# Output projection of the even layer moved to the linked quad schedule with alternating PSUM banks, and reordered sums of squares in the final norm

A Trainium2 kernel in Tile, reviewed for correctness before it was run.

## The reference

~~~python
import jax, jax.numpy as jnp
from jax import lax
import numpy as np
D_MODEL = 1024
BATCH = 1
SEQ = 1024
DEPTH = 2
GRID_W = 64
CTX_LEN = 256
W_CONV = D_MODEL
W_LRU = D_MODEL
W_EVEN = W_CONV + W_LRU
N_LRU_HEADS = 8
LRU_HEAD_DIM = W_LRU // N_LRU_HEADS
CONV_WIDTH = 31
CONV_PAD = (15, 15)
SHORT_CONV_WIDTH = 4
SHORT_CONV_PAD = (2, 1)
LRU_C = 8.0
W_POOL = 2 * D_MODEL
POOL_WINDOWS = (2, 4, 8, 16)
N_POOL_GROUPS = len(POOL_WINDOWS)
POOL_GROUP_DIM = W_POOL // N_POOL_GROUPS
N_EVEN = (DEPTH + 1) // 2
N_ODD = DEPTH // 2
RMS_EPS = 1e-6
LN_EPS = 1e-5
kernel_name = "hybrid_conv_rglru_pool_prefix_dit"
def rmsnorm(x, g):
    xf = x.astype(jnp.float32)
    y = xf * lax.rsqrt(jnp.mean(xf * xf, axis=-1, keepdims=True) + RMS_EPS)
    return (y * g.astype(jnp.float32)).astype(x.dtype)
def layernorm(x, g, b):
    xf = x.astype(jnp.float32)
    mu = jnp.mean(xf, axis=-1, keepdims=True)
    var = jnp.mean(jnp.square(xf - mu), axis=-1, keepdims=True)
    y = (xf - mu) * lax.rsqrt(var + LN_EPS) * g.astype(jnp.float32) + b.astype(jnp.float32)
    return y.astype(x.dtype)
def modulate(h, shift, scale):
    return h * (1 + scale) + shift
def depthwise_conv(u, w, b, pad):
    y = lax.conv_general_dilated(
        u, w[:, None, :].astype(u.dtype), window_strides=(1,), padding=(pad,),
        dimension_numbers=("NWC", "WIO", "NWC"), feature_group_count=u.shape[-1])
    return y + b.astype(u.dtype)
def conformer_conv(va, vg, p):
    u = va * jax.nn.sigmoid(vg)
    u = depthwise_conv(u, p["conv_w"], p["conv_b"], CONV_PAD)
    return jax.nn.silu(layernorm(u, p["ln_g"], p["ln_b"]))
def lru_coeffs(u2, p):
    bn, n = u2.shape[0], u2.shape[1]
    uf = u2.astype(jnp.float32)
    uh = uf.reshape(bn, n, 2, N_LRU_HEADS, LRU_HEAD_DIM)
    gr = jnp.einsum("bnkhi,khij->bnkhj", uh, p["w_r"].astype(jnp.float32)).reshape(bn, n, 2, W_LRU)
    gi = jnp.einsum("bnkhi,khij->bnkhj", uh, p["w_i"].astype(jnp.float32)).reshape(bn, n, 2, W_LRU)
    r = jax.nn.sigmoid(gr + p["b_r"].astype(jnp.float32))
    i = jax.nn.sigmoid(gi + p["b_i"].astype(jnp.float32))
    log_a = -LRU_C * r * jax.nn.softplus(-p["lam"].astype(jnp.float32))
    a = jnp.exp(log_a)
    bx = jnp.sqrt(-jnp.expm1(2.0 * log_a)) * (i * uf)
    return a, bx
def lru_scan(a, bx, h0, with_outputs):
    def step(h, ab):
        at, bt = ab
        h = at * h + bt
        return h, (h if with_outputs else None)
    hT, hs = lax.scan(step, h0, (jnp.swapaxes(a, 0, 1), jnp.swapaxes(bx, 0, 1)))
    return hT, hs
def rglru_branch(xb, p, h0, with_outputs):
    u = depthwise_conv(xb, p["sconv_w"], p["sconv_b"], SHORT_CONV_PAD)
    u2 = jnp.stack([u, u[:, ::-1]], axis=2)
    a, bx = lru_coeffs(u2, p)
    hT, hs = lru_scan(a, bx, h0, with_outputs)
    if not with_outputs:
        return None, hT
    y = hs[:, :, 0] + hs[::-1, :, 1]
    return jnp.swapaxes(y, 0, 1).astype(xb.dtype), hT
def even_mixer(h, h0, p):
    z = h @ p["w_in"]
    va, vg, ga, xb, gb = jnp.split(
        z, [W_CONV, 2 * W_CONV, 3 * W_CONV, 3 * W_CONV + W_LRU], axis=-1)
    y_a = conformer_conv(va, vg, p) * jax.nn.silu(ga)
    y_b, hT = rglru_branch(xb, p, h0, True)
    y_b = y_b * jax.nn.silu(gb)
    return jnp.concatenate([y_a, y_b], axis=-1) @ p["w_out"], hT
def multiscale_pool(u):
    n = u.shape[1]
    uf = u.astype(jnp.float32)
    s = jnp.pad(jnp.cumsum(uf, axis=1), ((0, 0), (1, 0), (0, 0)))
    t = jnp.arange(n)
    parts = []
    for g, w in enumerate(POOL_WINDOWS):
        lo = jnp.clip(t - w // 2, 0, n)
        hi = jnp.clip(t + w // 2, 0, n)
        sg = s[:, :, g * POOL_GROUP_DIM:(g + 1) * POOL_GROUP_DIM]
        cnt = (hi - lo).astype(jnp.float32)[None, :, None]
        parts.append((sg[:, hi] - sg[:, lo]) / cnt)
    return (jnp.concatenate(parts, axis=-1) - uf).astype(u.dtype)
def odd_mixer(h, p, on_grid):
    bn, n = h.shape[0], h.shape[1]
    z = h @ p["w_in"]
    u, g = jnp.split(z, [W_POOL], axis=-1)
    if on_grid:
        rows = n // GRID_W
        d = multiscale_pool(u.reshape(bn * rows, GRID_W, W_POOL)).reshape(bn, n, W_POOL)
    else:
        d = multiscale_pool(u)
    d = d.reshape(bn, n, N_POOL_GROUPS, POOL_GROUP_DIM)
    y = jnp.einsum("bngi,gij->bngj", d, p["w_grp"]).reshape(bn, n, W_POOL) * p["scale"]
    return (y * jax.nn.silu(g)) @ p["w_out"]
def setup_inputs(seed: int = 0) -> dict:
    key = jax.random.key(seed)
    ks = jax.random.split(key, 32)
    f32 = jnp.float32
    def nrm(k, shape, s):
        return s * jax.random.normal(k, shape, f32)
    ua = jax.random.uniform(ks[20], (N_EVEN, 2, W_LRU), f32, 0.9, 0.999)
    pa = ua ** (1.0 / LRU_C)
    lam = jnp.log(pa) - jnp.log1p(-pa)
    return {
        "x": nrm(ks[0], (BATCH, SEQ, D_MODEL), 1.0),
        "c": nrm(ks[1], (BATCH, D_MODEL), 1.0),
        "ctx": nrm(ks[2], (BATCH, CTX_LEN, D_MODEL), 1.0),
        "c_ctx": nrm(ks[3], (D_MODEL,), 1.0),
        "norm_g": 1.0 + nrm(ks[4], (DEPTH, D_MODEL), 0.1),
        "mod_w": nrm(ks[5], (DEPTH, D_MODEL, 3 * D_MODEL), 0.5 * D_MODEL ** -0.5),
        "mod_b": nrm(ks[6], (DEPTH, 3 * D_MODEL), 0.02),
        "ev_w_in": nrm(ks[7], (N_EVEN, D_MODEL, 3 * W_CONV + 2 * W_LRU), D_MODEL ** -0.5),
        "ev_conv_w": nrm(ks[8], (N_EVEN, CONV_WIDTH, W_CONV), CONV_WIDTH ** -0.5),
        "ev_conv_b": nrm(ks[9], (N_EVEN, W_CONV), 0.02),
        "ev_ln_g": 1.0 + nrm(ks[10], (N_EVEN, W_CONV), 0.1),
        "ev_ln_b": nrm(ks[11], (N_EVEN, W_CONV), 0.02),
        "ev_sconv_w": nrm(ks[12], (N_EVEN, SHORT_CONV_WIDTH, W_LRU), SHORT_CONV_WIDTH ** -0.5),
        "ev_sconv_b": nrm(ks[13], (N_EVEN, W_LRU), 0.02),
        "ev_w_r": nrm(ks[14], (N_EVEN, 2, N_LRU_HEADS, LRU_HEAD_DIM, LRU_HEAD_DIM), LRU_HEAD_DIM ** -0.5),
        "ev_b_r": nrm(ks[15], (N_EVEN, 2, W_LRU), 0.02),
        "ev_w_i": nrm(ks[16], (N_EVEN, 2, N_LRU_HEADS, LRU_HEAD_DIM, LRU_HEAD_DIM), LRU_HEAD_DIM ** -0.5),
        "ev_b_i": nrm(ks[17], (N_EVEN, 2, W_LRU), 0.02),
        "ev_lam": lam,
        "ev_w_out": nrm(ks[18], (N_EVEN, W_EVEN, D_MODEL), W_EVEN ** -0.5),
        "od_w_in": nrm(ks[21], (N_ODD, D_MODEL, 2 * W_POOL), D_MODEL ** -0.5),
        "od_w_grp": nrm(ks[22], (N_ODD, N_POOL_GROUPS, POOL_GROUP_DIM, POOL_GROUP_DIM), POOL_GROUP_DIM ** -0.5),
        "od_scale": 1.0 + nrm(ks[23], (N_ODD, W_POOL), 0.1),
        "od_w_out": nrm(ks[24], (N_ODD, W_POOL, D_MODEL), W_POOL ** -0.5),
        "final_g": 1.0 + nrm(ks[25], (D_MODEL,), 0.1),
    }
def reference(x, c, ctx, c_ctx, norm_g, mod_w, mod_b,
              ev_w_in, ev_conv_w, ev_conv_b, ev_ln_g, ev_ln_b, ev_sconv_w, ev_sconv_b,
              ev_w_r, ev_b_r, ev_w_i, ev_b_i, ev_lam, ev_w_out,
              od_w_in, od_w_grp, od_scale, od_w_out, final_g):
    bn = x.shape[0]
    sc = jax.nn.silu(c)
    scc = jax.nn.silu(c_ctx)
    for l in range(DEPTH):
        ctx_out_needed = any(j % 2 == 0 for j in range(l + 1, DEPTH))
        shift, scale, gate = jnp.split(sc @ mod_w[l] + mod_b[l], 3, axis=-1)
        hx = modulate(rmsnorm(x, norm_g[l]), shift[:, None], scale[:, None])
        if ctx_out_needed or l % 2 == 0:
            shift_c, scale_c, gate_c = jnp.split(scc @ mod_w[l] + mod_b[l], 3, axis=-1)
            hc = modulate(rmsnorm(ctx, norm_g[l]), shift_c, scale_c)
        j = l // 2
        if l % 2 == 0:
            pe = {"w_in": ev_w_in[j], "conv_w": ev_conv_w[j], "conv_b": ev_conv_b[j],
                  "ln_g": ev_ln_g[j], "ln_b": ev_ln_b[j], "sconv_w": ev_sconv_w[j],
                  "sconv_b": ev_sconv_b[j], "w_r": ev_w_r[j], "b_r": ev_b_r[j],
                  "w_i": ev_w_i[j], "b_i": ev_b_i[j], "lam": ev_lam[j], "w_out": ev_w_out[j]}
            h0 = jnp.zeros((bn, 2, W_LRU), jnp.float32)
            if ctx_out_needed:
                out_c, h_ctx = even_mixer(hc, h0, pe)
            else:
                xb_c = hc @ pe["w_in"][:, 3 * W_CONV:3 * W_CONV + W_LRU]
                _, h_ctx = rglru_branch(xb_c, pe, h0, False)
            out_x, _ = even_mixer(hx, h_ctx, pe)
        else:
            po = {"w_in": od_w_in[j], "w_grp": od_w_grp[j], "scale": od_scale[j], "w_out": od_w_out[j]}
            if ctx_out_needed:
                out_c = odd_mixer(hc, po, False)
            out_x = odd_mixer(hx, po, True)
        x = x + gate[:, None] * out_x
        if ctx_out_needed:
            ctx = ctx + gate_c * out_c
    return rmsnorm(x, final_g)
_drawn_inputs = setup_inputs
def setup_inputs(seed=0):
    import zlib
    import numpy as np
    out = dict(_drawn_inputs(seed))
    spreads = {}
    factors = {'ctx': 9.584,
     'ev_conv_b': 8.0,
     'ev_ln_g': 6.256,
     'ev_ln_b': 32.485,
     'ev_b_r': 51.438,
     'ev_b_i': 25.016,
     'od_scale': 3.492}
    for name, (base, spread) in spreads.items():
        noise = np.random.default_rng([zlib.crc32(name.encode()), seed]).standard_normal(out[name].shape)
        drawn = base * np.exp(spread * noise) if base else spread * noise
        out[name] = __import__('jax').numpy.asarray(drawn.astype(out[name].dtype))
    for name, factor in factors.items():
        out[name] = (out[name] * factor).astype(out[name].dtype)
    return out
~~~

## The kernel before

This version passed the check below.

Parts that the change does not touch are left out, as marked.

~~~python
from contextlib import ExitStack, nullcontext
import numpy as np
import concourse.bass as bass
import concourse.tile as tile
from concourse import mybir
from concourse._compat import with_exitstack
F32 = mybir.dt.float32
F32R = mybir.dt.float32r
AF = mybir.ActivationFunctionType
ALU = mybir.AluOpType
PSUM = bass.MemoryType.PSUM
P = 128
S = 1024
C = 256
E = C + S
D = 1024
KT = D // P
H = 512
HALF = (slice(0, H), slice(H, S))
ROW = 64
GROUPS = (1, 3, 2, 0)
WINDOWS = tuple(2 << g for g in GROUPS)
PADW = 8
PW = ROW + 2 * PADW
NR = H // ROW
O_CONVW = 0
O_CONVB = O_CONVW + KT * 31
O_LNG = O_CONVB + KT
O_L4 = O_LNG + KT
O_SCW = O_L4 + KT
O_SCB = O_SCW + KT * 4
O_BR = O_SCB + KT
O_BI = O_BR + 2 * KT
O_LAM = O_BI + 2 * KT
O_NG = O_LAM + 2 * KT
O_MB = O_NG + 2 * KT
O_OS = O_MB + 2 * 3 * KT
O_FG = O_OS + 2 * KT
N_SM = O_FG + KT
BOPS = ("b11", "t1", "t2", "b21", "t3", "b22", "t4")
@with_exitstack
def body(ctx, tc, xT, ctxT, cc, ccol, modT, modW, win, gw, wout, wu, grp, wg, wo1, small, edge, ident, outT):
    nc = tc.nc
    mult, add, sub = ALU.mult, ALU.add, ALU.subtract
    base = ctx.enter_context(tc.tile_pool(name="base", bufs=1))
    dpool = ctx.enter_context(tc.tile_pool(name="dpool", bufs=16))
    xpool = ctx.enter_context(tc.tile_pool(name="xpool", bufs=KT))
    wpool = ctx.enter_context(tc.tile_pool(name="wpool", bufs=2))
    tpool = ctx.enter_context(tc.tile_pool(name="tpool", bufs=4))
    apool = ctx.enter_context(tc.tile_pool(name="apool", bufs=2))
    pm = ctx.enter_context(tc.tile_pool(name="pm", bufs=4, space=PSUM))
    pc = ctx.enter_context(tc.tile_pool(name="pc", bufs=1, space=PSUM))
    dram = ctx.enter_context(tc.tile_pool(name="dram", bufs=1, space=bass.MemoryType.DRAM))
    wfold = [dram.tile([4, P, KT, P], F32, tag=f"wfold{g}", name=f"wfold{g}") for g in range(4)]
    yb_raw = [dram.tile([P, S], F32, tag=f"yb_raw{j}", name=f"yb_raw{j}") for j in range(KT)]
    y_raw = [{n: dram.tile([P, 2 * S], F32, tag=f"y_{n}_{p}", name=f"y_{n}_{p}") for n in BOPS} for p in range(2)]
    x1_part = [dram.tile([P, S], F32, tag=f"x1_part{j}", name=f"x1_part{j}") for j in range(KT)]
    def dtile(name, dt=F32):
        return dpool.tile([P, S], dt, tag="d", name=name)
    def xtile(name, dt=F32):
        return xpool.tile([P, S], dt, tag="x", name=name)
    def ttile(name):
        return tpool.tile([P, H], F32, tag="t", name=name)
    def atile(name):
        return apool.tile([P, NR * PW], F32, tag="acc", name=name)
    def psum(name):
        return pm.tile([P, H], F32, tag="mm", name=name)
    def wide(name):
        return pc.tile([P, S], F32, tag="xb", name=name)
    def banks(name, n):
# ... lines 71 to 73 left out
        return [pc.tile([P, H], F32, tag=f"c{i}", name=f"{name}_{i}") for i in range(2)]
    def split(src, hi, lo, eng):
        return (nc.scalar.copy(hi, src),
                eng.tensor_tensor(out=lo, in0=src, in1=hi.bitcast(F32), op=sub))
    def held(after):
        return tc.issue_after(after.ins) if after is not None else nullcontext()
    def split_held(src, hi, lo, eng, low):
# ... lines 81 to 83 left out
    class Written:
        def __init__(self, eng):
            self.eng, self.last = eng, None
        def __getattr__(self, name):
            def run(*args, **kw):
                with ExitStack() as octx:
                    if self.last is not None:
# ... lines 91 to 102 left out
    pe = [None]
    def mm(*args, **kw):
        with ExitStack() as pctx:
            if pe[0] is not None:
# ... lines 107 to 110 left out
    def wload(src, name, eng, n=D, out=None):
        raw = wpool.tile([P, n], F32, tag="wr", name=f"wr_{name}")
        load(raw, src)
        if out is None:
            hi = wpool.tile([P, n], F32R, tag="wh", name=f"wh_{name}")
            lo = wpool.tile([P, n], F32R, tag="wl", name=f"wl_{name}")
# ... lines 117 to 132 left out
    sm = base.tile([P, N_SM], F32, name="sm")
    eg = base.tile([P, 4 * 16], F32, name="eg")
    def col(o, n=1):
        return sm[:, o : o + n]
    ones = base.tile([P, P], F32, name="ones")
    nc.vector.memset(ones, 1.0 / D)
    ones_r = base.tile([P, P], F32R, name="ones_r")
    nc.vector.tensor_copy(out=ones_r, in_=ones)
    eps_r = base.tile([P, 1], F32, name="eps_r")
    nc.vector.memset(eps_r, 1e-6)
    eps_l = base.tile([P, 1], F32, name="eps_l")
    nc.vector.memset(eps_l, 1e-5)
    tiny = base.tile([P, 1], F32, name="tiny")
    nc.vector.memset(tiny, 1e-34)
    NL = 2 * KT
    lam = col(O_LAM, NL)
    chalf = base.tile([P, NL], F32, name="chalf")
    cneg = base.tile([P, NL], F32, name="cneg")
    sa = base.tile([P, NL], F32, name="sa")
    sb = base.tile([P, NL], F32, name="sb")
    sz = base.tile([P, NL], F32, name="sz")
# ... lines 154 to 172 left out
    def row_sums(ms, accs, mm):
        for q in range(2):
            for i in range(4):
                c = (2 * i + q) % 4 * P
                mm(ms[32 * i : 32 * i + 32, q * P : (q + 1) * P], ones[:, :32], accs[i // 2][:, c : c + P],
                   start=True, stop=True, skip_group_check=True)
    def row_spread(rx, sel, parts, mm):
        for i in range(4):
            for t in range(2):
# ... lines 182 to 187 left out
    m0 = base.tile([P, 2, 3 * KT], F32, name="m0")
    a0 = base.tile([P, 2, KT], F32, name="a0")
    m1 = base.tile([P, 1, 3 * KT], F32, name="m1")
    a1 = base.tile([P, 1, KT], F32, name="a1")
# ... lines 192 to 230 left out
    EVAC = 1000
    ctpool = tc.alloc_tile_pool(name="ctpool", bufs=4)
    cpool = tc.alloc_tile_pool(name="cpool", bufs=1)
    def ctile(name, dt):
        return ctpool.tile([P, D], dt, tag="ct", name=name)
    cL = cpool.tile([P, D], F32, name="cL")
    with ExitStack() as sctx:
        fpool = sctx.enter_context(tc.tile_pool(name="fpool", bufs=5))
        gpool = sctx.enter_context(tc.tile_pool(name="gpool", bufs=7))
        spool = sctx.enter_context(tc.tile_pool(name="spool", bufs=1))
        A, V = Written(nc.scalar), Written(nc.vector)
        acc = [atile("ssq0"), atile("ssq1")]
        accc = spool.tile([P, C], F32, name="ssqc")
        ccv = spool.tile([P, KT, 2], F32, name="ccv")
        cpad = spool.tile([P, KT, 32], F32, name="cpad")
        V.memset(cpad, 0.0)
        sel = tpool.tile([P, H], F32R, tag="t", name="sel")
# ... lines 248 to 253 left out
        def g_load(n, part=slice(0, D)):
            if n not in gs:
                raws["g", n] = dtile(f"graw_{n}")
                gs[n] = [gpool.tile([P, D], F32R, tag="g", name=f"{v}_{n}") for v in ("gh", "gl")]
            load(raws["g", n][:, part], grp[n // 2, n % 2][:, part])
        def w_load(n, src=None):
            raws[n] = wpool.tile([P, D], F32, tag="wr", name=f"wr_{n}")
            load(raws[n], wu[n // 4, n % 4] if src is None else src)
        def w_tiles(n):
            if n not in ws:
                ws[n] = [wpool.tile([P, D], F32R, tag=v, name=f"{v}_{n}") for v in ("wh", "wl")]
# ... lines 265 to 284 left out
        def fold_copy(n, s):
            if s == 0:
                outs[n] = fpool.tile([P, S], F32, tag="fo", name=f"fo_{n}").rearrange("p (m s c) -> p m s c", s=2, c=P)
# ... lines 288 to 421 left out
        parts = tpool.tile([P, 2, 2 * P], F32R, tag="t", name="hl_x")
# ... lines 423 to 564 left out
    def gate_dot(m, raw):
        vec(nc.vector.scalar_tensor_tensor, out=raw, in0=raw, scalar=1.0, in1=cL,
            op0=mult, op1=mult, accum_out=m0[:, 0, m : m + 1])
    def on(eng, f, *args, **kw):
        with ExitStack() as octx:
            if eng in last:
                octx.enter_context(tc.issue_after(last[eng].ins))
            last[eng] = f(*args, **kw)
        return last[eng]
    def act(*args, **kw):
        return on("act", nc.scalar.activation, *args, **kw)
    def cast(dst, src):
        return on("act", nc.scalar.copy, dst, src)
    def gp(*args, **kw):
        return on("pool", nc.gpsimd.tensor_tensor, *args, **kw)
    def mm3_fixed(ps, w, xs, cols):
# ... lines 581 to 591 left out
    def raw_load(src, name):
        raw = wpool.tile([P, D], F32, tag="wr", name=f"wr_{name}")
        nc.sync.dma_start(raw, src)
        return raw
    def raw_split(raw, name):
        hi = wpool.tile([P, D], F32R, tag="wh", name=f"wh_{name}")
        lo = wpool.tile([P, D], F32R, tag="wl", name=f"wl_{name}")
# ... lines 599 to 602 left out
    NT = 15
    wsum = base.tile([P, KT, NT], F32, name="wsum")
    taps = col(O_CONVW, KT * 31).rearrange("p (j k) -> p j k", k=31)
    nc.vector.tensor_tensor(out=wsum, in0=taps[:, :, 0 : 2 * NT : 2], in1=taps[:, :, 1 : 2 * NT : 2], op=add)
    edges = base.tile([P, KT], F32, name="edges")
    edge_junk = base.tile([P, 8], F32, name="edge_junk")
# ... lines 609 to 659 left out
    NSPREAD = 5
# ... lines 661 to 693 left out
    with ExitStack() as actx:
        upool = actx.enter_context(tc.tile_pool(name="upool", bufs=4, reuse_waits="tile"))
        lpool = actx.enter_context(tc.tile_pool(name="lpool", bufs=1))
        L = [lpool.tile([P, E], F32, tag=f"l{i}", name=f"l{i}") for i in range(6)]
        def utile(name, dt=F32):
            return upool.tile([P, E], dt, tag="u", name=name)
# ... lines 700 to 761 left out
        for j in range(KT):
# ... lines 763 to 769 left out
            if state is None:
                ctx_split()
                decay_exp()
                wva = [wpool.tile([P, D], F32R, tag=v, name=f"{v}_va0") for v in ("wh", "wl")]
# ... lines 774 to 798 left out
            gwh, gwl = [tpool.tile([P, H], F32R, tag="t", name=f"w{n}_gw{j}") for n in "hl"]
            raw = wpool.tile([P, H], F32, tag="wr", name=f"wr_gw{j}")
# ... lines 801 to 903 left out
        hi = wpool.tile([P, D], F32R, tag="wh", name="wh_gb4")
        lo = wpool.tile([P, D], F32R, tag="wl", name="wl_gb4")
# ... lines 906 to 913 left out
    vpool = ctx.enter_context(tc.tile_pool(name="vpool", bufs=2, reuse_waits="tile"))
    d2pool = ctx.enter_context(tc.tile_pool(name="d2pool", bufs=16, reuse_waits="tile"))
    def d2tile(name, dt=F32):
        return d2pool.tile([P, S], dt, tag="d2", name=name)
    hpool = ctx.enter_context(tc.tile_pool(name="hpool", bufs=1))
    m1p = hpool.tile([P, 2 * KT, 2], F32, name="m1p")
    cH = hpool.tile([P, H], F32, tag="cH", name="cH")
    def vtile(name):
        return vpool.tile([P, H], F32, tag="v", name=name)
    KH = KT // 2
    def operand(ops, name, alloc, x):
# ... lines 925 to 927 left out
        ops[name] = halves(hi), halves(lo)
    def split_op(ops, name, i, src):
        hi, lo = ops[name]
        return split(src, hi[i], lo[i], nc.vector)
    def block_sums(b11, b12, b21, b22, t3, eng, whole=True):
        eng.tensor_tensor(out=t3, in0=b22, in1=b12, op=sub)
        eng.tensor_tensor(out=b12, in0=b12, in1=b11, op=sub)
# ... lines 935 to 938 left out
    loaded, parted, subbed = [None], [], [None]
    def wquad(*args, mid=None, **kw):
        ops = {}
        for _ in wquad_steps(ops, *args, **kw):
# ... lines 943 to 945 left out
    def wquad_steps(ops, src, name, ring, late=False, hold=None):
        raw = []
        for i in range(2):
            r = wpool.tile([P, D], F32, tag="wr", name=f"wr_{name}_{i}")
# ... lines 950 to 976 left out
        if not late:
            ops[4] = op(a22, 4)
    def prod(ps, w, op, first, last):
        xh, xl = op
        for k in range(KH):
# ... lines 982 to 987 left out
        return mm
    def quad(w, name, ops, put, ahead=None, tied=False, mid=None, pend=None):
        p1, p2, p3, p4, p5, p6, p7 = w
        a, c, b = psum(f"qa_{name}"), psum(f"qc_{name}"), psum(f"qb_{name}")
# ... lines 992 to 1028 left out
    ended_ = [None]
    def keep_part(parts, name, i, x):
        parts[i] = ttile(f"s{i}_{name}")
        kept_[0] = nc.scalar.copy(parts[i], x)
    kept_ = [None]
    def wr_tile(name):
        return wpool.tile([P, D], F32, tag="wr", name=name)
# ... lines 1036 to 1076 left out
    def mean_parts(acc_, name):
        hi, lo = [tpool.tile([P, H], F32R, tag="t", name=f"{n}_{name}") for n in ("mh", "ml")]
        cast(hi, acc_)
        vec(nc.vector.tensor_tensor, out=lo, in0=acc_, in1=hi.bitcast(F32), op=sub)
        return hi, lo
    def mean(ps, parts):
        for n, v in enumerate(parts):
            on("pe", nc.tensor.matmul, ps, ones_r, v, start=(n == 0), stop=(n == 1))
    def ln_mean(h, parts):
        lnmu[h], lnsq[h] = banks(f"mu{h}", h)
        mean(lnmu[h], parts)
# ... lines 1088 to 1100 left out
    lnrt, lnr = {}, {}
    def ln_root(h, parts):
        ps, lnr[h] = banks(f"ms_ln{h}", h)
        mean(ps, parts)
# ... lines 1105 to 1154 left out
    def ga_evict(j, h):
        v = us[j][:, HALF[h]]
        vec(nc.vector.tensor_tensor, out=v, in0=v, in1=gaps[j, h], op=mult)
    for n, j in enumerate((0, KH)):
        for h in range(2):
            ga_product(j, gws[2 * KT + n], h)
            if (n, h) == (0, 1):
                ln_root(1, lnparts)
    for h in range(2):
        ga_silu(0, h)
        ln_scale(h)
        for j in (0, KH, 1, KH + 1, 2, KH + 2, 3, KH + 3):
            ln_silu(j, h)
        ga_evict(0, h)
    for h in range(2):
        ga_silu(KH, h)
        ga_evict(KH, h)
    fixed[0] = False
    def mod_halves():
        for q in range(2):
            load_c(0, cH, HALF[q])
            for k in range(KT):
                for n in (k, KT + k):
                    raw = ttile(f"mod1_{n}_{q}")
                    nc.sync.dma_start(raw, modT[1, n, :, HALF[q]])
                    nc.vector.scalar_tensor_tensor(out=raw, in0=raw, scalar=1.0, in1=cH, op0=mult, op1=mult,
                                                   accum_out=m1p[:, n, q : q + 1])
# ... lines 1182 to 1190 left out
    def ring_w(name):
        nonlocal ring_n
        tag = ("wh", "wl", "d", "d")[ring_n % 4]
        ring_n += 1
        return dtile(name, F32R) if tag == "d" else wpool.tile([P, D], F32R, tag=tag, name=name)
    def wo_weights(m):
        return wquad([wout[m + i, 0] for i in range(2)], f"woa{m}", ring_w)
    wo_ops = {}
    wo_steps = wquad_steps(wo_ops, [wout[i, 0] for i in range(2)], "woa0", ring_w)
    ya = {}
    for name in BOPS[:4]:
        operand(ya, name, d2tile, "ya")
    kept = {name: [] for name in BOPS[4:]}
    for i in range(KH):
        (b11, b12), (b21, b22) = [[us[j][:, h] for h in HALF] for j in (i, KH + i)]
        t1, t2, t3, t4 = b11, ttile(f"yat2_{i}"), b12, b21
        for j in (i, KH + i):
            if i:
                w = wload(win[2 * KT + j], f"ga{j}", nc.gpsimd)
            if j == KT - 1:
                next(wo_steps)
            for h in range(2):
                if i:
                    ps = psum(f"ga{j}_{h}")
                    mm3(ps, w, (hh, hl), HALF[h])
                    nc.scalar.activation(ps, ps, AF.Silu)
                    v = us[j][:, HALF[h]]
                    nc.vector.tensor_tensor(out=v, in0=v, in1=ps, op=mult)
                if h == 0:
                    split_op(ya, "b11" if j == i else "b21", i, us[j][:, HALF[0]])
            if j == i:
                nc.vector.tensor_tensor(out=t1, in0=b12, in1=b11, op=sub)
                split_op(ya, "t1", i, t1)
        nc.vector.tensor_tensor(out=t2, in0=b22, in1=t1, op=sub)
        t2_low = split_op(ya, "t2", i, t2)[1]
        nc.vector.tensor_tensor(out=t3, in0=b22, in1=b12, op=sub)
        nc.vector.tensor_tensor(out=t4, in0=b21, in1=t2, op=sub)
        for name, v in zip(BOPS[4:], (t3, b22, t4)):
            kept[name].append(v)
        for _ in range((4, 6, 0, 0)[i]):
            next(mods)
    all_of(wo_steps)
    w0 = tuple(wo_ops[n] for n in range(1, 8))
    for name in BOPS[4:]:
        operand(ya, name, dtile, "ya")
        with tc.issue_after(t2_low.ins):
            for i in range(KH):
                split_op(ya, name, i, kept[name][i])
    x1 = [None] * KT
    squared, added = [None], [None]
    nacc = [atile("n1acc0"), atile("n1acc1")]
    def square_acc(acc_, v, first, name):
        if first:
            nc.scalar.activation(acc_, v, AF.Square)
        else:
            q = ttile(name)[:, : v.shape[-1]]
            squared[0] = nc.scalar.activation(q, v, AF.Square)
            added[0] = nc.vector.tensor_tensor(out=acc_, in0=acc_, in1=q, op=add)
    def woa(m, w, ahead):
        for q in range(2):
            x1[m + q] = xtile(f"x1_{m + q}")
        def put(i, h, x, part):
            v, dr = x1[m + i][:, HALF[h]], x1_part[m + i][:, HALF[h]]
            if part != 1:
                nc.sync.dma_start(v, dr)
            nc.vector.scalar_tensor_tensor(out=v, in0=x, scalar=m0[:, 0, 2 * KT + m + i : 2 * KT + m + i + 1],
                                           in1=v, op0=mult, op1=add)
            if part != 0:
                if m < KT - 4 or (m == KT - 4 and (i, h) == (0, 0)):
                    nc.sync.dma_start(dr, v)
                else:
                    late.append((dr, v))
                    if wlate:
                        late_stores()
                square_acc(nacc[h][:, :H], v, (m, i) == (0, h), f"n1q{m}_{i}_{h}")
        return quad(w, f"woa{m}", ya, put, ahead, m == KT - 2)
    late, wlate, g2, w2 = [], [], [], []
    def late_stores():
        while late:
            with tc.issue_after(wlate[0].ins):
                nc.sync.dma_start(*late.pop(0))
    W2 = [None, None, dtile, dtile]
    def w_raw(g, kp, out, eng=nc.gpsimd, low=None):
        raw = wpool.tile([P, D], F32, tag="wr", name=f"wr_wu_{g}_{kp}")
        d = nc.sync.dma_start(raw, wu[g, kp])
        if out is None:
            hi, lo = [wpool.tile([P, D], F32R, tag=v, name=f"{v}_wu_{g}_{kp}") for v in ("wh", "wl")]
# ... lines 1278 to 1281 left out
    def woa_ahead(m):
# ... lines 1283 to 1285 left out
        if m == KT - 4:
            sel2.append(hpool.tile([P, H], F32R, tag="cH", name="sel2"))
            selector(sel2[0], nc.gpsimd)
        if m == KT - 2:
            with ExitStack() as octx:
                for v in parted:
                    octx.enter_context(tc.issue_after(v.ins))
                g2.append(fold_in(2, d2tile, d2tile))
                octx.enter_context(tc.issue_after(graws[2].ins))
                for kp in range(2):
                    d, w_ = w_raw(2, kp, W2[kp], nc.vector)
                    w2.append(w_)
            wlate.append(d)
            late_stores()
        return w
    sel2 = []
    for m in range(0, KT, 2):
        w0 = woa(m, w0, lambda: woa_ahead(m))
    dsh = hpool.tile([P, KH], F32, name="dsh")
    nc.vector.tensor_tensor(out=dsh, in0=m1[:, 0, KH:KT], in1=m1[:, 0, 0:KH], op=sub)
    last["pe"] = ended_[0]
    with tc.issue_after(squared[0].ins):
        nc.scalar.activation(hpool.tile([P, 1], F32, name="spare"), eps_r, AF.Sqrt)
    def mmo(*args, **kw):
        return on("pe", nc.tensor.matmul, *args, **kw)
    def fold_run(g, kp, gs, w):
        for ps, a, b, start, stop in fold_steps(g, kp, gs, w, vtile):
# ... lines 1313 to 1315 left out
    fold_run(2, 0, g2[0], w2[0])
    ms_n = wide("ms_n")[:, : 2 * P]
    with tc.high_priority(offset=EVAC):
        row_sums(ms_n, nacc, mmo)
# ... lines 1320 to 1322 left out
        nparts = tpool.tile([P, 2, 2 * P], F32R, tag="t", name="hl_n")
# ... lines 1324 to 1327 left out
    fold_run(2, 1, g2[0], w2[1])
    rs = banks("rs", 0)
    with tc.high_priority(offset=EVAC):
        row_spread(rs, sel2[0], nparts, mmo)
    idD = hpool.tile([P, H], F32, tag="cH", name="idD")[:, :P]
    nc.sync.dma_start(idD, ident)
    for kp in range(2, 4):
        fold_run(2, kp, g2[0], w2[kp])
    for kp in range(2):
        fold_run(3, kp, g3, w3[kp])
    def ring_x(name):
        return xpool.tile([P, S], F32R, tag="x", name=name)
    first_ring = iter(["wh", "wl", "wh", "wl"])
    def ring_first(name):
        tag = next(first_ring, None)
        return dtile(name, F32R) if tag is None else wpool.tile([P, D], F32R, tag=tag, name=name)
# ... lines 1344 to 1426 left out
    NK = 2 * KT
# ... lines 1428 to 1468 left out
    def wo_ring(tags):
        def ring(name):
# ... lines 1471 to 1473 left out
            if tag == "x":
                return xpool.tile([P, S], F32R, tag="x", name=name)
            return wpool.tile([P, D], F32R, tag=tag, name=name)
        return ring
    def wo1_weights(part, m, mid=None):
        return wquad([wo1[m + i, part] for i in range(2)], f"wo{part}_{m}", wo1_ring,
                     part == 1 and m >= KT - 4, mid=mid)
    wo1_ring = wo_ring(iter(["x", "x", "x", "wh", "wl", "wh", "wl"] + ["wh", "wl", "d", "d"] * 14))
    vps, silu = [], [None]
    for m in range(0, NK, 2):
        wv = wv0 if m == 0 else v_weights(m, ring_x)
        if m == 0:
            for i in range(4):
                vp = wpool.tile([P, D], F32, tag=("wh", "wl")[i % 2], name=f"vp{i}")[:, : NR * PW]
# ... lines 1488 to 1530 left out
        if m == NK - 2:
# ... lines 1532 to 1534 left out
            def first_out():
                with tc.issue_after(kept_[0].ins):
                    for v in y_late:
                        split(*v, nc.vector)
                return wo1_weights(0, 0)
        for i in range(2):
            for h in range(2):
                pool(m + i, h, vps[2 * i + h])
        w = quad(wq, f"g{m}", bx, to_gate, first_out if m == NK - 2 else None)
        if m == NK - 2:
            with tc.issue_after(silu[0].ins):
# ... lines 1546 to 1554 left out
    GAINED = ((0, 1, 2, 3), (1, 2, 3))
    def square_fin(m, h, cols, v):
        first = fin[h] is None
        if first:
            fin[h] = atile(f"fin{h}")
        square_acc(fin[h][:, cols], v, first, f"fq{m}_{h}_{cols.start}")
        if m in GAINED[h]:
            nc.scalar.activation(v, v, AF.Identity, scale=col(O_FG + m))
    def gated(k, v, x):
        return nc.vector.scalar_tensor_tensor(out=v, in0=x, scalar=m1[:, 0, 2 * KT + k : 2 * KT + k + 1],
                                              in1=v, op0=mult, op1=add)
    xp_n = [0]
    def copied(name, x):
        t = ttile(f"b_{name}")
        copied_[0] = nc.scalar.copy(t, x)
        return t
    copied_, kept_out = [None], []
    def stores(after, n):
        with held(after):
            for _ in range(n):
                nc.scalar.dma_start(*kept_out.pop(0))
    chain = [None]
    def linked(*args):
        with held(chain[0]):
            chain[0] = prod(*args)
        return chain[0]
    def spare(name):
        a, c = banks(f"qac_{name}", 0)
        return a, c, wide(f"qb_{name}")[:, HALF[1]]
    def quad_linked(w, name, ops, put, ahead, order, pend, other):
        p1, p2, p3, p4, p5, p6, p7 = w
        a, c, b = spare(name) if other else [psum(f"q{n}_{name}") for n in "acb"]
        linked(a, p1, ops["b11"], True, False)
        with tc.high_priority(offset=EVAC):
            evac = nc.scalar.copy(b, a)
        linked(c, p5, ops["t1"], True, False)
        with tc.high_priority(offset=EVAC):
            put(1, 1, c, 0)
            stores(kept_[0], len(kept_out))
        if pend is not None:
            pend()
        linked(b, p6, ops["t2"], False, False)
        with tc.high_priority(offset=EVAC):
            put(0, 1, b, 0)
        linked(a, p2, ops["b21"], False, True)
        with tc.high_priority(offset=EVAC):
            put(0, 0, a, None)
        with tc.issue_after(evac.ins):
            nxt_ = ahead()
        for name in order:
            if name == "t3":
                linked(b, p7, ops["t3"], False, False)
                with tc.high_priority(offset=EVAC):
                    put(1, 1, b, 1)
            else:
                linked(c, p3, ops["b22"], False, True)
                with tc.high_priority(offset=EVAC):
                    put(0, 1, c, 1)
        def last():
            linked(b, p4, ops["t4"], False, True)
            with tc.high_priority(offset=EVAC):
                put(1, 0, b, None)
        return nxt_, last
    def second_late():
        with tc.issue_after(kept_[0].ins):
            for v in y_late[2:]:
                split_held(*v, nc.vector, parted[1])
    last_ = None
    for m in range(0, KT, 2):
        def put(i, h, x, part, m=m, parts={}):
            if part == 0:
                keep_part(parts, f"wo0_{m}", i, x)
                return
            xp_n[0] += 1
            t = (vtile, lambda name: atile(name)[:, :H])[xp_n[0] % 2](f"xp{m}_{i}_{h}")
            nc.sync.dma_start(t, x1_part[m + i][:, HALF[h]])
            if part == 1:
                if i == 1:
                    x = copied(f"wo0_{m}", x)
                    stores(copied_[0], len(kept_out) - (m > 0))
                s = x if i == 0 else parts[i]
                nc.vector.tensor_tensor(out=s, in0=x, in1=parts[i], op=add)
                x = s
            gated(m + i, t, x)
            kept_out.append((x1_part[m + i][:, HALF[h]], t))
            if (m, i, h, part) == (2, 1, 1, 1):
                y_sums(NK - 2)
        def nxt(m=m):
            if m == 0:
                with tc.issue_after(kept_[0].ins):
                    for v in y_late[:2]:
                        split(*v, nc.vector)
# ... lines 1647 to 1654 left out
        if m == KT - 2:
            with tc.issue_after(loaded[0].ins):
                y_operands(1, iter([xtile] * 2), BOPS[1:3])
        w, last_ = quad_linked(w, f"wo0_{m}", yops[0], put, nxt, ("b22", "t3") if m else ("t3", "b22"), last_,
                               m % 4 == 2)
        if m == 2:
            with tc.issue_after(loaded[0].ins):
                y_operands(1, iter([xtile]), BOPS[:1], lambda name, dt: xtile(name, dt), hold=copied_[0])
    def x2_load(m):
        with tc.issue_after(loaded[0].ins):
            for k in (m, m + 1):
                x1[k] = (xtile if k < KH else dtile)(f"x2_{k}")
                nc.sync.dma_start(x1[k], x1_part[k])
    x2_load(0)
    def wo1_put(m):
        def put(i, h, x, part):
            v = x1[m + i][:, HALF[h]]
            if i == 1 and part == 1:
# ... lines 1673 to 1677 left out
    class Quad:
        def __init__(self, w, name, put, tiles):
            self.w, self.put = dict(zip(range(1, 8), w)), put
            self.ps = dict(zip("acb", tiles))
        def bank(self, n):
            return self.ps[n]
        def run(self, op):
            n, p, first, last, args = dict(
                b11=("a", 1, True, False, None), t1=("c", 5, True, False, (1, 1, 0)),
# ... lines 1687 to 1690 left out
            if args is not None:
                i, h, part = args
                with tc.high_priority(offset=EVAC):
                    self.put(i, h, self.bank(n), part)
        def copy(self):
            with tc.high_priority(offset=EVAC):
                self.evac = nc.scalar.copy(self.bank("b"), self.bank("a"))
# ... lines 1698 to 1706 left out
    with tc.issue_after(q0.evac.ins):
# ... lines 1708 to 1713 left out
        for v in late_:
            split(*v, nc.vector)
        with held(y_loaded[1]):
            x2_load(2)
    q2 = Quad(w, "wo1_2", wo1_put(2), spare("wo1_2"))
    q2.run("b11")
    q0.run("t3")
    q0.run("b22")
    q2.run("t1")
    q2.copy()
    q0.run("t4")
    q2.run("t2")
    q2.run("b21")
    with tc.issue_after(q2.evac.ins):
        w = wo1_weights(1, 4)
        x2_load(4)
    q2.run("b22")
    q2.run("t3")
    ops = yops[1]
    tail = {}
    def t(eng, f, *args, **kw):
        with ExitStack() as octx:
            if eng in tail:
                octx.enter_context(tc.issue_after(tail[eng].ins))
            tail[eng] = f(*args, **kw)
        return tail[eng]
    def square(k, cols, alloc=ttile):
# ... lines 1741 to 1743 left out
        return q
    def fin_add(cols, q):
        h = cols.start // H
        acc_ = fin[h][:, cols.start - h * H : cols.stop - h * H]
        return nc.vector.tensor_tensor(out=acc_, in0=acc_, in1=q, op=add)
    def last_half0(m, w, ahead=None, pend=None):
        p1, p2, p3, p4, p5, p6, p7 = w
        a, d, b = psum(f"qa_l{m}"), psum(f"qd_l{m}"), psum(f"qb_l{m}")
        (x0, x1_), (y0, y1) = [[x1[m + i][:, h] for h in HALF] for i in range(2)]
        with held(chain[0] if pend is not None else None):
            prod(a, p1, ops["b11"], True, False)
        with tc.high_priority(offset=EVAC):
            evac = nc.scalar.copy(b, a)
        if pend is None:
            mm = prod(d, p4, ops["t4"], True, True)
        else:
            mm = linked(d, p4, ops["t4"], True, True)
        with tc.high_priority(offset=EVAC):
            gated(m + 1, y0, d)
        if pend is not None:
            pend("t4")
        nxt = None
        if ahead is not None:
            with tc.issue_after(evac.ins):
                nxt = ahead()
        with tc.issue_after(mm.ins):
            prod(b, p6, ops["t2"], False, False)
        with tc.high_priority(offset=EVAC):
            gated(m, x1_, b)
        mm = prod(a, p2, ops["b21"], False, True)
        with tc.high_priority(offset=EVAC):
            gated(m, x0, a)
            fin_add(HALF[0], square(m, HALF[0]))
        with tc.issue_after(mm.ins):
            mm = prod(b, p7, ops["t3"], False, True)
        with tc.high_priority(offset=EVAC):
            gated(m + 1, y0, b)
            fin_add(HALF[0], square(m + 1, HALF[0]))
            vec = gated(m + 1, y1, b)
        return nxt, mm, vec
    m = KT - 4
    wa = w
    def last_weights():
        w = wo1_weights(1, KT - 2)
        x2_load(KT - 2)
        return w
    wb, _, _ = last_half0(m, wa, last_weights, q2.run)
    _, tail["pe"], tail["dve"] = last_half0(m + 2, wb)
    t("act", nc.scalar.activation, dsh[:, 0:1], fin[0][:, 0:1], AF.Sqrt)
    fps = [*(banks(f"fin_ms{h}", h) for h in range(2)), [psum("fin_ms2")] * 2]
# ... lines 1794 to 1803 left out
    def third(m, w, c, cols):
        product(w[2], "b22", c, cols, False)
    def gate(k, cols, x):
        t("dve", gated, k, x1[k][:, cols], x)
        return square(k, cols, d2tile)
    def sums(n, a, nt, start, stop):
        for c in range(nt):
            t("pe", nc.tensor.matmul, fps[n][0][:, c : c + 1], a[:, c * P : (c + 1) * P], ones[:, 0:1],
              start=(start and (stop or c == 0)), stop=stop, skip_group_check=True)
    def root(n, nt):
        r = hpool.tile([P, nt], F32, tag=f"rf_{n}", name=f"rf_{n}")
        t("act", nc.scalar.activation, r, fps[n][0][:, :nt], AF.Sqrt, bias=eps_r)
        return r
    def spread(n, r):
        w = r.shape[-1] * P
        t("dve", nc.vector.reciprocal, r, r)
        d = ttile(f"dg_{n}")[:, :w]
        for c in range(w // P):
            t("dve", nc.vector.tensor_scalar, out=d[:, c * P : (c + 1) * P], in0=idD, scalar1=r[:, c : c + 1],
              scalar2=None, op0=mult)
        return d
    def rows_of(n, d):
        w = d.shape[-1]
        v = fps[n][1][:, -w:]
        t("pe", nc.tensor.matmul, v, ones, d, start=True, stop=True, skip_group_check=True)
        rr = dtile(f"rr_{n}")[:, :w]
        t("act", nc.scalar.copy, rr, v)
        return v, rr
    def out(cols, by_pool, by_vec, v, rr):
# ... lines 1833 to 1839 left out
        def vec():
            k = by_vec.pop(0)
            t("dve", nc.vector.scalar_tensor_tensor, out=piece(k), in0=x1[k][:, cols],
              scalar=col(O_FG + k), in1=v, op0=mult, op1=mult)
        def store(k0, by_act=False):
# ... lines 1845 to 1847 left out
                t("act", nc.scalar.dma_start, dst, v2)
            else:
                nc.sync.dma_start(dst, v2)
        return vec, store
    def fin_part(n):
        return fin[1][:, local[n]]
    def squares(n, parts, first, last):
        for i, a in enumerate(parts):
            sums(n, a, 2, first and i == 0, last and i == len(parts) - 1)
    s5 = fifth(m, wa, c4, HALF[1])
    sums(0, fin[0], 4, True, True)
    r0 = root(0, 4)
    s7 = [fifth(m + 2, wb, c6[0][:, : H // 2], part[0])]
    d0 = spread(0, r0)
    v0 = rows_of(0, d0)
    s7.append(fifth(m + 2, wb, c6[1][:, : H // 2], part[1]))
    q5 = gate(m + 1, HALF[1], s5)
    q7 = [gate(m + 3, part[0], s7[0])]
    vec0, store0 = out(HALF[0], (0, 1, 2, 3), [6, 7, 4, 5], *v0)
    vec0()
    vec0()
    store0(6)
    third(m, wa, c4[:, local[0]], part[0])
    q7.append(gate(m + 3, part[1], s7[1]))
    vec0()
    store0(0)
    third(m + 2, wb, c6[0][:, : H // 2], part[0])
    q4 = [gate(m, part[0], c4[:, local[0]])]
    vec0()
    store0(4)
    third(m, wa, c4[:, local[1]], part[1])
    q6 = [gate(m + 2, part[0], c6[0][:, : H // 2])]
    squares(1, [fin_part(0), q5[:, local[0]], q7[0], q4[0], q6[0]], True, True)
    third(m + 2, wb, c6[1][:, : H // 2], part[1])
    store0(2)
    ra = root(1, 2)
    q4.append(gate(m, part[1], c4[:, local[1]]))
    da = spread(1, ra)
    va = rows_of(1, da)
    squares(2, [fin_part(1), q5[:, local[1]], q7[1], q4[1]], True, False)
    q6.append(gate(m + 2, part[1], c6[1][:, : H // 2]))
    squares(2, [q6[1]], False, True)
    veca, storea = out(part[0], (2, 3, 1), [6, 7, 4, 5, 0], *va)
    veca()
    veca()
    storea(6)
    rb = root(2, 2)
    db = spread(2, rb)
# ... lines 1896 to 1908 left out
def layout(i):
    f = lambda a: np.ascontiguousarray(np.asarray(a))
    def cols(w):
        k, m = w.shape
# ... lines 1913 to 1920 left out
    w_out = np.asarray(i["ev_w_out"])[0]
    groups = lambda a, ax: np.concatenate([np.split(np.asarray(a), 4, axis=ax)[g] for g in GROUPS], axis=ax)
    od_in = np.asarray(i["od_w_in"])[0]
    od_in = np.concatenate([groups(od_in[:, : 2 * D], 1), groups(od_in[:, 2 * D :], 1)], axis=1)
# ... lines 1925 to 1955 left out
    edge = np.tile(edge.reshape(1, 64), (P, 1))
# ... lines 1957 to 1974 left out
def kernel(**inputs):
# ... lines 1976 to 1979 left out
    for name, a in arrays.items():
        args.append(nc.dram_tensor(name, a.shape, mybir.dt.from_np(a.dtype), kind="ExternalInput").ap())
    args.append(nc.dram_tensor("outT", (KT, P, S), F32, kind="ExternalOutput").ap())
# ... lines 1983 to 1988 left out
~~~

## The change

The even layer's output projection now runs on `quad_linked`, as the odd layer's already does. Products are chained on the tensor engine, quads alternate between the `pm` banks and the `spare` banks, and each quad's last product is deferred into the next quad so that evacuation and weight splitting are hidden. For the first quad the `t3` product is deferred as well, and the split of the `t4` operand moves into the preparation of the second quad's weights. In the tail, most squares are added into `fin[1]` on the vector engine, so fewer column-sum matmuls remain before each root.

~~~diff
--- before.py
+++ after.py
@@ -1193,9 +1193,9 @@
         tag = ("wh", "wl", "d", "d")[ring_n % 4]
         ring_n += 1
         return dtile(name, F32R) if tag == "d" else wpool.tile([P, D], F32R, tag=tag, name=name)
     def wo_weights(m):
-        return wquad([wout[m + i, 0] for i in range(2)], f"woa{m}", ring_w)
+        return wquad([wout[m + i, 0] for i in range(2)], f"woa{m}", ring_w, mid=last_split if m == 2 else None)
     wo_ops = {}
     wo_steps = wquad_steps(wo_ops, [wout[i, 0] for i in range(2)], "woa0", ring_w)
     ya = {}
     for name in BOPS[:4]:
@@ -1230,13 +1230,19 @@
         for _ in range((4, 6, 0, 0)[i]):
             next(mods)
     all_of(wo_steps)
     w0 = tuple(wo_ops[n] for n in range(1, 8))
+    def split_kept(name):
+        for i in range(KH):
+            split_op(ya, name, i, kept[name][i])
     for name in BOPS[4:]:
         operand(ya, name, dtile, "ya")
-        with tc.issue_after(t2_low.ins):
-            for i in range(KH):
-                split_op(ya, name, i, kept[name][i])
+        if name != "t4":
+            with tc.issue_after(t2_low.ins):
+                split_kept(name)
+    def last_split():
+        with tc.issue_after(parted[1].ins):
+            split_kept("t4")
     x1 = [None] * KT
     squared, added = [None], [None]
     nacc = [atile("n1acc0"), atile("n1acc1")]
     def square_acc(acc_, v, first, name):
@@ -1245,9 +1251,58 @@
         else:
             q = ttile(name)[:, : v.shape[-1]]
             squared[0] = nc.scalar.activation(q, v, AF.Square)
             added[0] = nc.vector.tensor_tensor(out=acc_, in0=acc_, in1=q, op=add)
-    def woa(m, w, ahead):
+    copied_, kept_out = [None], []
+    def stores(after, n):
+        with held(after):
+            for _ in range(n):
+                nc.scalar.dma_start(*kept_out.pop(0))
+    linked_ = [None]
+    def linked(*args):
+        with held(linked_[0]):
+            linked_[0] = prod(*args)
+        return linked_[0]
+    def spare(name):
+        a, c = banks(f"qac_{name}", 0)
+        return a, c, wide(f"qb_{name}")[:, HALF[1]]
+    def quad_linked(w, name, ops, put, ahead, order, pend, other):
+        p1, p2, p3, p4, p5, p6, p7 = w
+        a, c, b = spare(name) if other else [psum(f"q{n}_{name}") for n in "acb"]
+        linked(a, p1, ops["b11"], True, False)
+        with tc.high_priority(offset=EVAC):
+            evac = nc.scalar.copy(b, a)
+        if isinstance(pend, tuple):
+            pend[0]()
+            pend = pend[1]
+        linked(c, p5, ops["t1"], True, False)
+        with tc.high_priority(offset=EVAC):
+            put(1, 1, c, 0)
+            if kept_out:
+                stores(kept_[0], len(kept_out))
+        if pend is not None:
+            pend()
+        linked(b, p6, ops["t2"], False, False)
+        with tc.high_priority(offset=EVAC):
+            put(0, 1, b, 0)
+        linked(a, p2, ops["b21"], False, True)
+        with tc.issue_after(evac.ins):
+            nxt_ = ahead()
+        with tc.high_priority(offset=EVAC):
+            put(0, 0, a, None)
+        def run(name):
+            n, p, ps = dict(t3=(1, p7, b), b22=(0, p3, c))[name]
+            linked(ps, p, ops[name], False, name == "b22")
+            with tc.high_priority(offset=EVAC):
+                put(n, 1, ps, 1)
+        for name in order:
+            run(name)
+        def last():
+            linked(b, p4, ops["t4"], False, True)
+            with tc.high_priority(offset=EVAC):
+                put(1, 0, b, None)
+        return nxt_, (last if len(order) == 2 else (lambda: run("t3"), last))
+    def woa(m, w, ahead, pend):
         for q in range(2):
             x1[m + q] = xtile(f"x1_{m + q}")
         def put(i, h, x, part):
             v, dr = x1[m + i][:, HALF[h]], x1_part[m + i][:, HALF[h]]
@@ -1262,9 +1317,10 @@
                     late.append((dr, v))
                     if wlate:
                         late_stores()
                 square_acc(nacc[h][:, :H], v, (m, i) == (0, h), f"n1q{m}_{i}_{h}")
-        return quad(w, f"woa{m}", ya, put, ahead, m == KT - 2)
+        return quad_linked(w, f"woa{m}", ya, put, ahead, {0: ("b22",), KT - 2: ("t3", "b22")}.get(m, ("b22", "t3")),
+                           pend, m % 4 == 2)
     late, wlate, g2, w2 = [], [], [], []
     def late_stores():
         while late:
             with tc.issue_after(wlate[0].ins):
@@ -1298,13 +1354,15 @@
             wlate.append(d)
             late_stores()
         return w
     sel2 = []
+    last_ = None
     for m in range(0, KT, 2):
-        w0 = woa(m, w0, lambda: woa_ahead(m))
+        w0, last_ = woa(m, w0, lambda: woa_ahead(m), last_)
+    last_()
     dsh = hpool.tile([P, KH], F32, name="dsh")
     nc.vector.tensor_tensor(out=dsh, in0=m1[:, 0, KH:KT], in1=m1[:, 0, 0:KH], op=sub)
-    last["pe"] = ended_[0]
+    last["pe"], linked_[0] = linked_[0], None
     with tc.issue_after(squared[0].ins):
         nc.scalar.activation(hpool.tile([P, 1], F32, name="spare"), eps_r, AF.Sqrt)
     def mmo(*args, **kw):
         return on("pe", nc.tensor.matmul, *args, **kw)
@@ -1567,55 +1625,8 @@
     def copied(name, x):
         t = ttile(f"b_{name}")
         copied_[0] = nc.scalar.copy(t, x)
         return t
-    copied_, kept_out = [None], []
-    def stores(after, n):
-        with held(after):
-            for _ in range(n):
-                nc.scalar.dma_start(*kept_out.pop(0))
-    chain = [None]
-    def linked(*args):
-        with held(chain[0]):
-            chain[0] = prod(*args)
-        return chain[0]
-    def spare(name):
-        a, c = banks(f"qac_{name}", 0)
-        return a, c, wide(f"qb_{name}")[:, HALF[1]]
-    def quad_linked(w, name, ops, put, ahead, order, pend, other):
-        p1, p2, p3, p4, p5, p6, p7 = w
-        a, c, b = spare(name) if other else [psum(f"q{n}_{name}") for n in "acb"]
-        linked(a, p1, ops["b11"], True, False)
-        with tc.high_priority(offset=EVAC):
-            evac = nc.scalar.copy(b, a)
-        linked(c, p5, ops["t1"], True, False)
-        with tc.high_priority(offset=EVAC):
-            put(1, 1, c, 0)
-            stores(kept_[0], len(kept_out))
-        if pend is not None:
-            pend()
-        linked(b, p6, ops["t2"], False, False)
-        with tc.high_priority(offset=EVAC):
-            put(0, 1, b, 0)
-        linked(a, p2, ops["b21"], False, True)
-        with tc.high_priority(offset=EVAC):
-            put(0, 0, a, None)
-        with tc.issue_after(evac.ins):
-            nxt_ = ahead()
-        for name in order:
-            if name == "t3":
-                linked(b, p7, ops["t3"], False, False)
-                with tc.high_priority(offset=EVAC):
-                    put(1, 1, b, 1)
-            else:
-                linked(c, p3, ops["b22"], False, True)
-                with tc.high_priority(offset=EVAC):
-                    put(0, 1, c, 1)
-        def last():
-            linked(b, p4, ops["t4"], False, True)
-            with tc.high_priority(offset=EVAC):
-                put(1, 0, b, None)
-        return nxt_, last
     def second_late():
         with tc.issue_after(kept_[0].ins):
             for v in y_late[2:]:
                 split_held(*v, nc.vector, parted[1])
@@ -1626,9 +1637,10 @@
                 keep_part(parts, f"wo0_{m}", i, x)
                 return
             xp_n[0] += 1
             t = (vtile, lambda name: atile(name)[:, :H])[xp_n[0] % 2](f"xp{m}_{i}_{h}")
-            nc.sync.dma_start(t, x1_part[m + i][:, HALF[h]])
+            with tc.issue_after(loaded[0].ins):
+                nc.sync.dma_start(t, x1_part[m + i][:, HALF[h]])
             if part == 1:
                 if i == 1:
                     x = copied(f"wo0_{m}", x)
                     stores(copied_[0], len(kept_out) - (m > 0))
@@ -1749,9 +1761,9 @@
     def last_half0(m, w, ahead=None, pend=None):
         p1, p2, p3, p4, p5, p6, p7 = w
         a, d, b = psum(f"qa_l{m}"), psum(f"qd_l{m}"), psum(f"qb_l{m}")
         (x0, x1_), (y0, y1) = [[x1[m + i][:, h] for h in HALF] for i in range(2)]
-        with held(chain[0] if pend is not None else None):
+        with held(linked_[0] if pend is not None else None):
             prod(a, p1, ops["b11"], True, False)
         with tc.high_priority(offset=EVAC):
             evac = nc.scalar.copy(b, a)
         if pend is None:
@@ -1850,20 +1862,18 @@
                 nc.sync.dma_start(dst, v2)
         return vec, store
     def fin_part(n):
         return fin[1][:, local[n]]
-    def squares(n, parts, first, last):
-        for i, a in enumerate(parts):
-            sums(n, a, 2, first and i == 0, last and i == len(parts) - 1)
     s5 = fifth(m, wa, c4, HALF[1])
     sums(0, fin[0], 4, True, True)
     r0 = root(0, 4)
     s7 = [fifth(m + 2, wb, c6[0][:, : H // 2], part[0])]
     d0 = spread(0, r0)
+    q5 = gate(m + 1, HALF[1], s5)
     v0 = rows_of(0, d0)
     s7.append(fifth(m + 2, wb, c6[1][:, : H // 2], part[1]))
-    q5 = gate(m + 1, HALF[1], s5)
     q7 = [gate(m + 3, part[0], s7[0])]
+    t("dve", fin_add, HALF[1], q5)
     vec0, store0 = out(HALF[0], (0, 1, 2, 3), [6, 7, 4, 5], *v0)
     vec0()
     vec0()
     store0(6)
@@ -1876,18 +1886,23 @@
     vec0()
     store0(4)
     third(m, wa, c4[:, local[1]], part[1])
     q6 = [gate(m + 2, part[0], c6[0][:, : H // 2])]
-    squares(1, [fin_part(0), q5[:, local[0]], q7[0], q4[0], q6[0]], True, True)
+    t("dve", fin_add, part[0], q7[0])
+    t("dve", fin_add, part[0], q4[0])
+    t("dve", fin_add, part[0], q6[0])
     third(m + 2, wb, c6[1][:, : H // 2], part[1])
     store0(2)
+    sums(1, fin_part(0), 2, True, True)
     ra = root(1, 2)
     q4.append(gate(m, part[1], c4[:, local[1]]))
+    t("dve", fin_add, part[1], q7[1])
+    q6.append(gate(m + 2, part[1], c6[1][:, : H // 2]))
     da = spread(1, ra)
+    sums(2, fin_part(1), 2, True, False)
+    sums(2, q4[1], 2, False, False)
     va = rows_of(1, da)
-    squares(2, [fin_part(1), q5[:, local[1]], q7[1], q4[1]], True, False)
-    q6.append(gate(m + 2, part[1], c6[1][:, : H // 2]))
-    squares(2, [q6[1]], False, True)
+    sums(2, q6[1], 2, False, True)
     veca, storea = out(part[0], (2, 3, 1), [6, 7, 4, 5, 0], *va)
     veca()
     veca()
     storea(6)
~~~

## The check

The check is the build for the chip, then a run in the instruction-level simulator with its race detector on. The run must end, and the outputs must be finite and agree with the reference within bounds. The ways it can end:

A. it passes
B. a data race: two accesses to the same memory (SBUF, PSUM or DRAM) that nothing orders, a PSUM bank conflict among them
C. a semaphore race: a wait that different increments can meet, or an increment or clear that is not ordered with a wait and can change what the wait sees
D. deadlock or hang: instructions wait on each other for ever, whether the build finds the cycle, the simulator stops, or the run times out
E. NaN or inf turns up in an output or on the way
F. wrong values: finite, but they differ from the reference by more than the check allows
G. a read of memory that was never written or still holds another tile's data, or an access out of bounds
H. the build refuses the kernel: no space, an operand or instruction that the hardware rules do not allow, or a check of the builder such as low-precision accumulation
I. the chip stops the program with an error

## The review, before the run

**Tail sums.** Half 1 receives q5 over its full width. Part 0 then receives q7[0], q4[0] and q6[0] through `fin_add` before `sums(1, fin_part(0), 2, True, True)`. Part 1 receives q7[1] by `fin_add`, and q4[1] and q6[1] by matmul. Every block is counted once. In `sums(2, ...)` only c == 0 of the first call has start set. `rows_of(1, da)`, placed between, writes `fps[1][1]`, which is another bank. Safe.

**PSUM banks.** The quads at m = 0 and 4 use three `pm` tiles. Those at m = 2 and 6 use `banks(..., 0)` and the second half of `wide`. The deferred t3 and t4 of quad 0 write `pm` banks while quad 2 fills the spare ones. The first half of `wide` is next wanted by `ms_n`, after `last_()`. No slot cycle is visible.

**Written bits.** `b` is seeded by `nc.scalar.copy(b, a)` and then accumulated with start False, so the bank's bits must already be set. `wo0` used the same `wide` half this way in the passing version. The earlier matmuls that set those bits are not all shown, which leaves a small risk.

**t4 split.** Its source is `us[KH+i][:, HALF[0]]`, which Tile keeps until its last reader. The split is traced in quad 0's `ahead`, before `last()` reads `ya["t4"]`. The `d` slots appear to suffice: t3 and b22 take 8, quad 0's weights 3, t4 4, and quad 2's first ring tile 1, making 16. Later ring tiles wait for quad 0 weights, all but p4 being releasable without t4.

**Pend plumbing.** Only m = 0 returns a tuple, and it is consumed by m = 2. The order for m = 6 has two names, so the `last_()` after the loop is callable. `linked_[0]` is reset before `wo0`.

**Residual load and gate.** `put` loads on part 0 or None and adds on part 1, which suits the new call order. The Winograd sums in a, b and c come out right.

**First write of `nacc[1]`.** This place deserves the least trust. `woa`'s `put` still ends with

`square_acc(nacc[h][:, :H], v, (m, i) == (0, h), ...)`

For h = 0 the first square must come from i = 0. That holds, because `put(0, 0, a, None)` precedes `put(1, 0, b, None)`. For h = 1 the flag is true only for i = 1, so `put(1, 1, b, 1)`, the evacuation of t3, must be the first finished block of half 1.

The change gives m = 0 the order `("b22",)` and returns `lambda: run("t3")` for later. `run("b22")` maps to n = 0 and calls `put(0, 1, c, 1)`. The comparison is (0, 0) == (0, 1), which is false, so `square_acc` takes its else branch:

`nc.vector.tensor_tensor(out=acc_, in0=acc_, in1=q, op=add)`

No earlier instruction wrote `nacc[1]`. It comes from `atile("n1acc1")` with no memset, and `apool` has two slots of tag `acc` that `ssq0` and `ssq1` used before. The add therefore reads bytes that still belong to an older tile.

Only then does quad 2 call `pend[0]()`, whose `put(1, 1, b, 1)` has first true and overwrites `nacc[1]` with `activation(acc_, v, AF.Square)`. Even if the read were tolerated, the square of block 0 would be lost. Half 1 of the second layer's norm would then sum 7 of 8 channel blocks, giving finite wrong values.

No dependency can repair this, because traced program order itself puts the add before the initialising write. The other quads are unaffected, since first is false throughout for m > 0.

The simulator refuses this add's read of an older tile's bytes, so the read should stop the run before any output comparison.

A 5%, B 2%, C 1%, D 5%, E 4%, F 9%, G 70%, H 3%, I 1%

Forecast: G

## The result

The version read memory that it had not written, or went out of bounds.

~~~text
RuntimeError: Attempt to read data for sbuf tensor n1acc1_5676 (id: 547) accessed memory that's potentially conflicting with
  - lnsum1_902 (line 65, id: 158)
~~~

## The repair

A later version passed the same check. Against the failing version:

~~~diff
--- before.py
+++ after.py
@@ -1311,19 +1311,19 @@
             nc.vector.scalar_tensor_tensor(out=v, in0=x, scalar=m0[:, 0, 2 * KT + m + i : 2 * KT + m + i + 1],
                                            in1=v, op0=mult, op1=add)
             if part != 0:
                 if m < KT - 4 or (m == KT - 4 and (i, h) == (0, 0)):
                     nc.sync.dma_start(dr, v)
                 else:
                     late.append((dr, v))
                     if wlate:
                         late_stores()
-                square_acc(nacc[h][:, :H], v, (m, i) == (0, h), f"n1q{m}_{i}_{h}")
+                square_acc(nacc[h][:, :H], v, (m, i) == (0, 0), f"n1q{m}_{i}_{h}")
         return quad_linked(w, f"woa{m}", ya, put, ahead, {0: ("b22",), KT - 2: ("t3", "b22")}.get(m, ("b22", "t3")),
                            pend, m % 4 == 2)
     late, wlate, g2, w2 = [], [], [], []
     def late_stores():
         while late:
             with tc.issue_after(wlate[0].ins):
                 nc.sync.dma_start(*late.pop(0))
     W2 = [None, None, dtile, dtile]
     def w_raw(g, kp, out, eng=nc.gpsimd, low=None):
~~~

## Why

The fault is a first-write test that no longer matches the order in which the blocks finish. `nacc[0]` and `nacc[1]` collect the squares for the second layer's norm, one per half of the sequence. Neither is cleared. `square_acc` initialises one by writing `activation(acc_, v, AF.Square)` when `first` is true; otherwise it runs `tensor_tensor(out=acc_, in0=acc_, in1=q, op=add)`, which reads the accumulator.

`woa`'s `put` passes `(m, i) == (0, h)` as `first`. For half 1 that is true only for block i = 1, so block 1 has to finish half 1 before block 0. The change moved `woa` onto `quad_linked` and kept this test.

Trace the calls of `put` for m = 0, where the order is `("b22",)`:

1. `put(1, 1, c, 0)` and `put(0, 1, b, 0)` have part 0, so `if part != 0` skips the squares.
2. `put(0, 0, a, None)` gives (0, 0) == (0, 0), which is true. `nacc[0]` is initialised correctly.
3. `run("b22")` looks up `b22=(0, p3, c)` and calls `put(0, 1, c, 1)`. The test is (0, 0) == (0, 1), which is false, so the add branch runs on `nacc[1]`.
4. The pair `(lambda: run("t3"), last)` is handed to the quad at m = 2. `pend[0]()` there calls `put(1, 1, b, 1)`. The test (0, 1) == (0, 1) is true, so the Square overwrites `nacc[1]`.
5. `last` then calls `put(1, 0, b, None)`, which adds to `nacc[0]` correctly.

Step 3 is the first instruction in code order to touch `nacc[1]`. It both reads and writes it, so the tile receives its slot at this add, and the slot still holds the bytes of its previous tenant.

`apool` has two slots of tag `acc`. The message names that tenant as `lnsum1_902 (line 65, ...)`. Counting the printed lines, line 65 is the `return apool.tile(...)` in `atile`, so `lnsum1` is an earlier `acc` tile. The simulator refuses the read of `n1acc1_5676`.

The repair changes only the test, to `(m, i) == (0, 0)`. Block 0 is now first in half 0 through step 2 and first in half 1 through step 3. Step 4 becomes an add, as step 5 already was.

This is a cure. The initialising write now precedes every read in code order, and each of the eight blocks is counted once per half. Silencing the read alone, for example with a memset of `nacc[1]`, would have left step 4 overwriting block 0's square (not run).

The other edits stand unchanged in the version that passed: the moved `t4` split, the alternating banks, the held residual load and the reordered tail sums. They have no part in this fault.

One thing is not settled. The body of the old `quad` is mostly left out, so its order of blocks cannot be read. That half 1 finished block 1 first there is inferred from the old test and from that version having passed.

## On a chip

Yes, by the code's logic. With nothing to refuse the read, the add would use stale bytes, the later Square would discard that result together with block 0's square, and half 1's norm would rest on seven of eight blocks: wrong values with no error. This rests on the code; no chip run is shown.

## The review in hindsight

The review named the right line and the right letter. The deciding step was to evaluate the unchanged condition against the new call order: "`run("b22")` maps to n = 0 and calls `put(0, 1, c, 1)`. The comparison is (0, 0) == (0, 1), which is false". It then saw that the deferred t3 would overwrite the accumulator, so the loss of block 0 was foreseen as well as the stale read.

It also chose correctly between G and F, because the stale read comes long before any output is compared.

The message adds one detail. The review named `ssq0` and `ssq1` as earlier users of the two `acc` slots, which the printed code supports; the tile in conflict was another `acc` tile, `lnsum1`. Its allocation is in lines left out, and the conclusion does not depend on which tile came before.

## What to carry to other kernels

When a change reorders or defers the pieces of a computation, look for every condition that decides "first" from loop indices, and evaluate it against the new order for each accumulator. An accumulator that starts by an overwriting write needs that write to come before every add in code order. A late one both exposes a stale read and drops what was added before it, so the condition or the order has to be corrected; clearing the tile alone would still lose the earlier adds.
